# A change to a kernel

A Trainium2 kernel in raw Bass. Each change is traced through the code before it is run; then its result is given, and at the end why.

## The inputs

From the reference program:

~~~python
D_MODEL = 1024
BATCH = 1
SEQ = 512
DEPTH = 1
CHUNK = 64
MIX_WIDTH = D_MODEL
ATTN_WIDTH = MIX_WIDTH // 2
ATTN_HEAD_DIM = 64
ATTN_HEADS = ATTN_WIDTH // ATTN_HEAD_DIM
ATTN_KV_HEADS = max(1, ATTN_HEADS // 4)
ATTN_GROUP = ATTN_HEADS // ATTN_KV_HEADS
WINDOW = 128
WIN_CHUNKS = WINDOW // CHUNK
DN_WIDTH = MIX_WIDTH - ATTN_WIDTH
DN_HEAD_DIM = 128
DN_HEADS = DN_WIDTH // DN_HEAD_DIM
DN_CONV_WIDTH = 4
N_EXPERTS = 32
TOP_K = 4
D_FF = D_MODEL
SWIGLU_LIMIT = 7.0
SWIGLU_ALPHA = 1.702
MOE_BLOCK = 128
NORM_EPS = 1e-6
IN_SIZES = (ATTN_HEADS * ATTN_HEAD_DIM, ATTN_KV_HEADS * ATTN_HEAD_DIM, ATTN_KV_HEADS * ATTN_HEAD_DIM,
            DN_WIDTH, DN_WIDTH, DN_WIDTH, DN_WIDTH, DN_HEADS, DN_HEADS)
IN_WIDTH = sum(IN_SIZES)
IN_SPLITS = tuple(int(s) for s in np.cumsum(IN_SIZES)[:-1])
kernel_name = "hybrid_swa_sink_gdn_moe_block"
_drawn_inputs = setup_inputs
def setup_inputs(seed: int = 0) -> dict:
    key = jax.random.key(seed)
    ks = jax.random.split(key, 18)
    f32 = jnp.float32
    L = DEPTH
    nrm = lambda k, s: jax.random.normal(k, s, f32)
    x = nrm(ks[0], (BATCH, SEQ, D_MODEL))
    norm_mix_w = 1.0 + 0.02 * nrm(ks[1], (L, D_MODEL))
    w_in = nrm(ks[2], (L, D_MODEL, IN_WIDTH)) * D_MODEL ** -0.5
    attn_q_norm_w = 1.0 + 0.02 * nrm(ks[3], (L, ATTN_HEAD_DIM))
    attn_k_norm_w = 1.0 + 0.02 * nrm(ks[4], (L, ATTN_HEAD_DIM))
    attn_sinks = 0.5 * nrm(ks[5], (L, ATTN_HEADS))
    dn_conv_w = nrm(ks[6], (L, DN_CONV_WIDTH, 3 * DN_WIDTH)) * DN_CONV_WIDTH ** -0.5
    dn_a_log = jnp.log(jax.random.uniform(ks[7], (L, DN_HEADS), f32, 1.0, 16.0))
    dt = jnp.exp(jax.random.uniform(ks[8], (L, DN_HEADS), f32, math.log(1e-3), math.log(1e-1)))
    dn_dt_bias = dt + jnp.log(-jnp.expm1(-dt))
    dn_out_norm_w = 1.0 + 0.02 * nrm(ks[9], (L, DN_HEAD_DIM))
    w_out = nrm(ks[10], (L, MIX_WIDTH, D_MODEL)) * MIX_WIDTH ** -0.5
    norm_ffn_w = 1.0 + 0.02 * nrm(ks[11], (L, D_MODEL))
    router_w = nrm(ks[12], (L, D_MODEL, N_EXPERTS)) * D_MODEL ** -0.5
    router_b = 0.01 * nrm(ks[13], (L, N_EXPERTS))
    expert_w_gate_up = nrm(ks[14], (L, N_EXPERTS, D_MODEL, 2 * D_FF)) * D_MODEL ** -0.5
    expert_b_gate_up = 0.01 * nrm(ks[15], (L, N_EXPERTS, 2 * D_FF))
    expert_w_down = nrm(ks[16], (L, N_EXPERTS, D_FF, D_MODEL)) * D_FF ** -0.5
    expert_b_down = 0.01 * nrm(ks[17], (L, N_EXPERTS, D_MODEL))
    return {"x": x, "norm_mix_w": norm_mix_w, "w_in": w_in, "attn_q_norm_w": attn_q_norm_w,
            "attn_k_norm_w": attn_k_norm_w, "attn_sinks": attn_sinks, "dn_conv_w": dn_conv_w,
            "dn_a_log": dn_a_log, "dn_dt_bias": dn_dt_bias, "dn_out_norm_w": dn_out_norm_w,
            "w_out": w_out, "norm_ffn_w": norm_ffn_w, "router_w": router_w, "router_b": router_b,
            "expert_w_gate_up": expert_w_gate_up, "expert_b_gate_up": expert_b_gate_up,
            "expert_w_down": expert_w_down, "expert_b_down": expert_b_down}
def setup_inputs(seed=0):
    import zlib
    import numpy as np
    out = dict(_drawn_inputs(seed))
    spreads = {}
    factors = {'attn_q_norm_w': 5.147,
     'attn_k_norm_w': 6.252,
     'attn_sinks': 8.0,
     'expert_b_gate_up': 8.0,
     'expert_b_down': 8.0,
     'dn_out_norm_w': 2.697,
     'router_b': 3.101}
    for name, (base, spread) in spreads.items():
        noise = np.random.default_rng([zlib.crc32(name.encode()), seed]).standard_normal(out[name].shape)
        drawn = base * np.exp(spread * noise) if base else spread * noise
        out[name] = __import__('jax').numpy.asarray(drawn.astype(out[name].dtype))
    for name, factor in factors.items():
        out[name] = (out[name] * factor).astype(out[name].dtype)
    return out
~~~

## The kernel

This version passes the check below. Parts that the changes do not touch are left out, as marked.

~~~python
from contextlib import ExitStack
import numpy as np
import concourse.bass as bass
from concourse import mybir
from concourse.alu_op_type import AluOpType as ALU
ACT = mybir.ActivationFunctionType
AX = mybir.AxisListType
F32 = mybir.dt.float32
I32 = mybir.dt.int32
U32 = mybir.dt.uint32
P = 128
D = 1024
S = 512
NT = S // P
KD = D // P
# ... lines 16 to 19 left out
HD = 4
NE, TOPK = 32, 4
EPS = 1e-6
BT = 32
MAXB = S * TOPK // BT + NE
QW = 256
HALF = BT // 2
QH = QW // 2
KP = 6
MOST = 20
COLS = S + BT
# ... lines 31 to 39 left out
def hybrid_block(nc, x, norm_mix_w, w_in, qn_w, kn_w, sinks, conv_w, a_log, dt_bias, out_norm_w, w_out,
                 norm_ffn_w, router_w, router_b, w_gu, b_gu, w_dn, b_dn, out):
    ctx = ExitStack()
    with ctx:
# ... lines 44 to 46 left out
        def S_(name):
            if name not in sems:
                sems[name] = ctx.enter_context(nc.semaphore(name))
            return sems[name]
        WE = [sb("W0", 24576), sb("W1", 24576)]
        W0, W1 = WE
        GUW = [w[:, 0:16384].rearrange("p (k n) -> p k n", k=KD) for w in WE]
        DNW = [w[:, 16384:24576].rearrange("p (k n) -> p k n", k=KD) for w in WE]
        ident = sb("ident", P)
        XG = sb("XG", QW)
        XT = sb("XT", 2 * P)
        SIG = sb("SIG", QW)
        AT = sb("AT", 2 * P)
        GUT = sb("GU", 2 * QW)
        GU = GUT[:, :].rearrange("p (g n) -> p g n", g=2)
        BGU = sb("BGU", 2 * QW)
        RAW = sb("RAW", 2 * QH)
        RAWP = [RAW[:, QH * p:QH * p + QH] for p in range(2)]
        HTS = sb("HTS", (KD - KP) * S)[:, :].rearrange("p (k n) -> p k n", k=KD - KP)
        ACC = sb("ACC", KD * COLS)
        ACCV = ACC[:, :].rearrange("p (k n) -> p k n", k=KD)
        YTV = ACCV[:, :, S:COLS]
        LATE = sb("LATE", MAXB + 3 + 2 * NE)
        GATEB = LATE[:, 0:MAXB + 1]
        ORDER = LATE[:, MAXB + 1:MAXB + 1 + NE].bitcast(I32)
        LASTB = LATE[:, MAXB + 1 + NE:MAXB + 2 + 2 * NE].bitcast(I32)
        MARK = LATE[:, MAXB + 2 + 2 * NE:MAXB + 3 + 2 * NE]
        TOK = sb("TOK", 2 * BT, I32)
        GATE = ACCV[:, 0, S:S + NT * TOPK]
        SSH, RSH, FWT = ACCV[:, 1, S:S + 4], ACCV[:, 1, S + 4:S + 8], ACCV[:, 1, S + 8:S + 16]
        SM = ACC[:, 6 * COLS + 96:7 * COLS - BT]
# ... lines 78 to 88 left out
        NGC = small(200, 16)
        EG, EGD, EGL = small(280, 16), small(296, 16), small(312, 16)
        SSK, SCQ2, RSK, SCQ = [small(328 + 16 * i, 16) for i in range(4)]
        SB = small(216, 16)
# ... lines 93 to 98 left out
        UT = W0[:, 4096:8192].rearrange("p (k n) -> p k n", k=KD)
        SL = [W0[:, 8192 + i * KD * SLABW:8192 + (i + 1) * KD * SLABW].rearrange("p (k n) -> p k n", k=KD) for i in range(NSL)]
# ... lines 101 to 115 left out
        CAT = W1[:, 20480:24576].rearrange("p (k n) -> p k n", k=KD)
# ... lines 117 to 122 left out
        B = [dict(VA=OB[:, c, :], KA=slot(W1, 22528 + 512 * c), KAT=slot(W1, 12288 + 512 * c), LT=slot(W1, 14336 + 512 * c),
# ... lines 124 to 141 left out
        ZNW = W0[:, 23856:23984]
# ... lines 143 to 147 left out
        RW = W0[:, 23296:23552].rearrange("p (k n) -> p k n", k=KD)
# ... lines 149 to 153 left out
        RT = W0[:, 20480:22272]
        OH = RT[:, 0:512].rearrange("p (t k e) -> p t k e", t=NT, k=TOPK)
        MASK = RT[:, 512:640].rearrange("p (t e) -> p t e", t=NT)
        IO32 = RT[:, 640:672]
        IOB = RT[:, 800:800 + MAXB + 1]
        ONE32 = RT[:, 900:932]
        STRU = RT[:, 932:1060]
        ONER = RT[:, 1060:1188]
        TOKM = RT[:, 1188:1192]
        PRE = RT[:, 1428:1556].rearrange("p (t e) -> p t e", t=NT)
        BLKI, TPOS, BLK = RT[:, 1196:1212].bitcast(I32), RT[:, 1212:1228], RT[:, 1228:1244]
        RKI = RT[:, 1276:1292].bitcast(I32)
        NBF, BEF, BSF = [RT[:, 1292 + 32 * i:1324 + 32 * i] for i in range(3)]
        NBI = RT[:, 1388:1420].bitcast(I32)
        SEL = AT[:, 0:P].rearrange("p (t m) -> p t m", t=NT)
        RANK0 = RT[:, 1748:1752]
        KEY, K8, KI8 = RT[:, 672:704], RT[:, 704:712], RT[:, 712:720].bitcast(U32)
        FEW, TOTAL = RT[:, 720:721], RT[:, 721:722]
        MOVED, NBZ, AFTER = RT[:, 724:756], RT[:, 764:796], RT[:, 1752:1784]
        GSUM, GREC = RT[:, 1420:1424], RT[:, 1424:1428]
        BASE = RT[:, 1620:1748].rearrange("p (t e) -> p t e", t=NT)
        LISTS = W0[:, 22272:24080]
        OHB = LISTS[:, 0:512].rearrange("p (t k e) -> p t k e", t=NT, k=TOPK)
        B1 = LISTS[:, 0:NT * TOPK * (MAXB + 1)].rearrange("p (t k b) -> p t k b", t=NT, k=TOPK)
# ... lines 178 to 184 stand in the diff
        XTV = XT[:, :].rearrange("p (c f) -> p c f", c=NC)
        ATV = AT[:, :].rearrange("p (c f) -> p c f", c=NC)
        PS = [ctx.enter_context(nc.psum_tensor(f"PS{i}", [P, 512], F32))[:, :] for i in range(2)]
        HTP = ctx.enter_context(nc.psum_tensor("HTP", [P, KP, 512], F32))
        PS += [HTP[:, i, :] for i in range(KP)]
        PSC = HTP[:, 2:4, :]
        PA = PS[0:2]
        TA, TB, AO, XP = PS[2], PS[3], PS[6], PS[7]
        RANKS = PS[0][:, 0:NT * NE].rearrange("p (t e) -> p t e", t=NT)
        COUNT = PS[1][:, 480:480 + NE]
        XSP = PS[1][:, 0:QW]
        LISTL, TOKL, GATEL = [PS[1][0:MAXB + 1, a:b] for a, b in ((256, 320), (256, 288), (288, 320))]
        GATEP = PS[1][:, 320:320 + MAXB + 1]
        LGP = [PS[5][:, 0:NE], PS[4][:, 0:NE]]
        GPS, DPS, YG = PS[0], PS[1][:, 0:QW], PS[1][:, QW:2 * QW]
        DPE = PS[7][:, 0:QW]
        GATED, UP = GU[:, 0, :], GU[:, 1, :]
        ACTV = GATED.rearrange("p (f c) -> p c f", c=NC)
        OP = [W0[:, D * t:D * t + D] for t in range(NT)]
        OPS = [PS[i] for i in (2, 3, 4, 5)]
        def bc(v, n):
            a = v.shape[1]
            return v.rearrange("p (a o) -> p a o", o=1).to_broadcast([P, a, n])
        def bm(v, a):
# ... lines 209 to 215 left out
        def within(i, most, why):
            return i if isinstance(i, int) else nc.s_assert_within(i, 0, most, skip_runtime_bounds_check_because=why)
        def tokens_of(engine, i, first, count):
            at = within(i, MAXB, "no routing gives more than MAXB blocks, and one is gathered behind them")
            row = TOK[i:i + 1, first:first + count] if isinstance(i, int) else bass.at_runtime_partition(TOK[0:1, first:first + count], at)
            return nc.values_load_multi_w_load_instructions(row, engines=[engine], min_val=0, max_val=COLS - 1 if first < BT else S - 1,
                                                            skip_runtime_bounds_check_because="a token, or a column behind the last one")[1]
# ... lines 223 to 227 left out
        def _(sp):
            def gu_bias(e, p):
                for q in range(4):
                    sp.dma_start(RAWP[p][q:P:32, :],
                                 b_gu[e].rearrange("(g j h n) -> g h j n", g=2, j=4, h=2)[q // 2, q % 2]).then_inc(S_(f"bias_in{p}"), 16)
            def dn_bias(e, p):
                for h in range(2):
                    sp.dma_start(RAWP[p][4 + h:P:32, :].rearrange("j (c x) -> j c x", c=4),
                                 b_dn[e].rearrange("(h c j x) -> h j c x", h=2, c=4, j=4)[h]).then_inc(S_(f"bias_in{p}"), 16)
            def gu_part(e, p, parts, through=None):
                for q in parts:
                    if through is not None:
# ... lines 240 to 242 left out
            def dn_part(e, p, parts, through=None):
                for q in parts:
                    if through is not None:
# ... lines 246 to 309 left out
            gu_part(0, 0, [3])
            sp.wait_ge(S_("masks"), 2)
            for p in range(2):
                gu_bias(p, p)
                dn_bias(p, p)
            sp.wait_ge(S_("att_proj"), 2 * NT)
            dn_part(0, 0, [0])
            sp.wait_ge(S_("uw_ps"), 2 * NT)
            gu_part(0, 0, [0])
            sp.wait_ge(S_("kv_ps"), NT - 1)
            gu_part(0, 0, [1])
            sp.wait_ge(S_("vnew"), NT - 1)
            sp.wait_ge(S_("o_ps"), 1)
            gu_part(0, 0, [2])
            sp.wait_ge(S_("o_ps"), NT)
            sp.wait_ge(S_("dn_out"), NT)
            gu_part(1, 1, [3])
            dn_part(1, 1, [0])
            sp.wait_ge(S_("outproj"), 2 * NT)
            gu_part(1, 1, [0])
            dn_part(1, 1, [1])
            sp.wait_ge(S_("hn_ready"), NT)
            sp.wait_ge(S_("ht_ps"), 2 * NT)
            gu_part(1, 1, [2])
            sp.wait_ge(S_("xs_ps"), 1)
# ... lines 335 to 341 stand in the diff
                e = sp.value_load(ORDER[0:1, bass.ds(at, 1)], min_val=0, max_val=NE - 1)
                gu_part(e, p, range(4), through)
                sp.wait_ge(S_("bdn_spread"), through)
                gu_bias(e, p)
                dn_bias(e, p)
                dn_part(e, p, range(2), through)
            with sp.Fori(1, NE // 2) as r:
                reload(2 * r, 0)
                reload(2 * r + 1, 1)
            for t in range(NT):
                sp.wait_ge(S_("op_a"), t + 1)
                sp.dma_start(out[t * P:(t + 1) * P, 0:512], OP[t][:, 0:512]).then_inc(S_("out_done"), 16)
                sp.wait_ge(S_("op_v"), t + 1)
                sp.dma_start(out[t * P:(t + 1) * P, 512:D], OP[t][:, 512:D]).then_inc(S_("out_done"), 16)
            sp.wait_ge(S_("out_done"), 32 * NT)
        @block.gpsimd
        def _(g):
            g.memset(XG[:, :], 0.0).then_inc(S_("p_a"), 1)
            g.memset(ident[:, :], 0.0).then_inc(S_("p_a"), 1)
            g.memset(ONES, 1.0).then_inc(S_("masks"), 1)
            g.memset(RAW[:, :], 0.0).then_inc(S_("masks"), 1)
            g.memset(TRIU, 1.0).then_inc(S_("p_a"), 1)
            g.memset(NEGM, 0.0).then_inc(S_("p_a"), 1)
            g.wait_ge(S_("p_a"), 4)
            g.affine_select(out=ident[:, :], in_=ident[:, :], compare_op=ALU.not_equal, fill=1.0, base=0,
# ... lines 367 to 397 left out
            g.memset(SYT, 0.0).then_inc(S_("t_zero"), 1)
            g.wait_ge(S_("t_zero"), NT + 1)
            g.memset(SYT[:, 0:256:17], 1.0).then_inc(S_("t_zero"), 1)
            q_decayed(3)
            corner_masked(2)
            corner_masked(3)
            g.wait_ge(S_("dn_out"), NT)
            g.memset(PRE[:, 0, :], 0.0).then_inc(S_("consts"), 1)
            g.iota(TOKM, pattern=[[P, NT]], base=-S, channel_multiplier=1, allow_small_or_imprecise_dtypes=True).then_inc(S_("consts"), 1)
            g.iota(IO32, pattern=[[1, 32]], base=0, channel_multiplier=0, allow_small_or_imprecise_dtypes=True).then_inc(S_("consts"), 1)
            g.iota(IOB, pattern=[[1, MAXB + 1]], base=0, channel_multiplier=0, allow_small_or_imprecise_dtypes=True).then_inc(S_("consts"), 1)
            g.memset(ONE32, 1.0).then_inc(S_("consts"), 1)
            g.memset(ONER, 1.0).then_inc(S_("consts"), 1)
            g.memset(STRU, 1.0).then_inc(S_("consts"), 1)
            g.wait_ge(S_("consts"), 7)
            g.affine_select(out=STRU, in_=STRU, compare_op=ALU.is_gt, fill=0.0, base=0,
                            pattern=[[1, P]], channel_multiplier=-1).then_inc(S_("consts"), 1)
            g.wait_ge(S_("mask"), 1)
            g.tensor_copy(PRE[:, 1, :], MASK[:, 0, :]).then_inc(S_("msum"), 1)
            g.wait_ge(S_("mask"), 2)
            g.tensor_tensor(PRE[:, 2, :], MASK[:, 0, :], MASK[:, 1, :], ALU.add).then_inc(S_("msum"), 1)
            g.wait_ge(S_("mask"), 3)
            g.wait_ge(S_("msum"), 2)
            g.tensor_tensor(PRE[:, 3, :], PRE[:, 2, :], MASK[:, 2, :], ALU.add).then_inc(S_("msum"), 1)
# ... lines 422 to 432 stand in the diff
                g.wait_ge(S_("yt_ready"), i + 2)
                if not (isinstance(i, int) and i == 0):
                    g.wait_ge(S_("v_added"), i)
                    g.wait_ge(S_("g_added"), i)
                for m in range(first, BT):
                    col = ACCV[:, :, bass.ds(toks[m - first], 1)]
                    ins = g.tensor_tensor(col, col, YTV[:, :, m:m + 1], ALU.add)
                ins.then_inc(S_("g_added"), 1)
            g.wait_ge(S_("hts"), 2)
            g.wait_ge(S_("tables"), 1)
            gather(1)
            g.wait_ge(S_("tables"), 2)
            ahead = g.value_load(LASTB[0:1, NE:NE + 1], min_val=NE - 3, max_val=MAXB - 3)
            gather(2)
            gather(3)
            add_tokens(0)
            with g.Fori(1, ahead + 1) as i:
                gather(i + 3)
                add_tokens(i)
            with g.Fori(ahead + 1, ahead + 2) as i:
                add_tokens(i)
            with g.Fori(ahead + 2, ahead + 3) as i:
                add_tokens(i, MOST)
        @block.scalar
        def _(a):
# ... lines 458 to 471 left out
            a.activation(AT[:, 0:1], ONES[:, 0:1], ACT.Sqrt)
# ... lines 473 to 519 left out
            def decays(c):
                b = B[c]
                a.wait_ge(S_("dsub"), c + 1)
                for h in range(HD):
                    hs = slice(h * P, (h + 1) * P)
                    ins = a.activation(b["DEC"][:, hs], b["DEC"][:, hs], ACT.Exp, bias=NGC[:, 4 * c + h:4 * c + h + 1])
                ins.then_inc(S_("decay"), 1)
# ... lines 527 to 536 left out
            for i in range(CHU + 2):
# ... lines 538 to 569 left out
                if 10 <= i:
                    hd = i - 10
                    a.wait_ge(S_("st_ps"), 5 + hd)
                    for t in range(NT):
                        ins = a.activation(B[t]["VA"][:, hd * P:(hd + 1) * P], XP[:, t * P:(t + 1) * P], ACT.Copy, scale=SB[:, 4 * t + hd:4 * t + hd + 1])
                    ins.then_inc(S_("tm_evac"), 1)
# ... lines 576 to 595 left out
            for key, factor, count in (("KBEG", EG, NT), ("KTE", EGD, NT - 1)):
                for c in range(count):
                    for h in range(HD):
                        hs = slice(h * P, (h + 1) * P)
                        ins = a.activation(B[c][key][:, hs], B[c]["KA"][:, hs], ACT.Copy, scale=factor[:, 4 * c + h:4 * c + h + 1])
                    ins.then_inc(S_("k_scaled"), 1)
# ... lines 602 to 659 left out
            a.activation(SIG[:, 1:2], ident[:, 0:1], ACT.Exp)
            for k in range(KP, KD):
                a.wait_ge(S_("late_ps"), 1)
                a.activation(HTS[:, k - KP, :], HTP[:, k - 2, :], ACT.Copy).then_inc(S_("hts"), 1)
            a.wait_ge(S_("v_gate"), NT)
            a.activation(GATE[:, :], GATE[:, :], ACT.Exp).then_inc(S_("gexp"), 1)
            a.activation(SIG[:, 0:1], ident[:, 0:1], ACT.Sigmoid)
# ... lines 667 to 669 left out
            def gather(i):
                toks = tokens_of(a.engine, i, BT, BT)
                a.wait_ge(S_("xt_ready"), i)
                for m in range(BT):
                    ins = a.activation(XGK[:, 0:KP, m:m + 1], HTP[:, :, bass.ds(toks[m], 1)], ACT.Copy)
                if not (isinstance(i, int) and i == 1):
                    for m in range(HALF):
                        ins = a.activation(XGK[:, KP:KD, m:m + 1], HTS[:, :, bass.ds(toks[m], 1)], ACT.Copy)
                ins.then_inc(S_("a_gathered"), 1)
            def sigmoid(i):
                a.wait_ge(S_("gate_ready"), i + 1)
                if not (isinstance(i, int) and i == 0):
# ... lines 682 to 684 left out
            a.wait_ge(S_("hts"), 2)
# ... lines 686 to 688 left out
            a.activation(GATEB, GATEP, ACT.Copy).then_inc(S_("lists_done"), 1)
            a.wait_ge(S_("tables"), 2)
            nb = a.value_load(LASTB[0:1, NE - 1:NE], min_val=NE - 1, max_val=MAXB - 1) + 1
# ... lines 692 to 702 left out
        def _(pe):
# ... lines 704 to 706 left out
            def u_transposes(t):
                pe.wait_ge(S_("u_ready"), t + 1)
                for half in range(2):
# ... lines 710 to 712 left out
                    for j in range(4):
                        k = 4 * half + j
                        last = pe.transpose(PS[2 + half][:, j * P:(j + 1) * P], X[:, t, k * P:(k + 1) * P], ident[:, :])
# ... lines 716 to 724 left out
            def tok_unit(n, inside=None):
# ... lines 726 to 732 left out
                for k in range(KD):
                    last = mm(PA[n % 2][:, 0:w], UT[:, k, t * P:(t + 1) * P], SL[s % NSL][:, k, 0:w], k == 0, k == KD - 1)
                    if k == KD // 2 and inside is not None:
# ... lines 736 to 740 left out
            def conv_unit(i):
# ... lines 742 to 745 left out
                for k in range(KD):
                    last = mm(PA[n % 2], SL[s % NSL][:, k, (i % 2) * P:(i % 2) * P + P], UT[:, k, :], k == 0, k == KD - 1)
                last.then_inc(S_("proj_ps"), 1)
            def qk_transposes(t):
# ... lines 750 to 753 left out
                for h in range(4):
                    pe.transpose(TA[:, h * P:(h + 1) * P], q[:, h * P:(h + 1) * P], ident[:, :])
                pe.transpose(TB[:, 0:P], q[:, 512:640], ident[:, :]).then_inc(S_("qk_ps"), 1)
# ... lines 757 to 760 left out
            pe.transpose(XP[:, 0:48], CWR, ident[0:48, 0:48]).then_inc(S_("cw_ps"), 1)
# ... lines 762 to 778 left out
            def turn_keys(c):
# ... lines 780 to 784 left out
                for h in range(HD):
                    last = pe.transpose(PS[4 + c % 2][:, h * P:(h + 1) * P], B[c]["KA"][:, h * P:(h + 1) * P], ident[:, :])
# ... lines 787 to 813 left out
            def turned(i):
# ... lines 815 to 822 left out
                elif 2 <= i:
# ... lines 824 to 833 left out
                    for t in range(NT):
                        last = pe.transpose(XP[:, t * P:(t + 1) * P], ST[u % 2][:, t * P:(t + 1) * P], ident[:, :])
                    last.then_inc(S_("st_ps"), 1)
            for i in range(CHU + 2):
# ... lines 838 to 871 left out
                if 1 <= i <= NCH:
# ... lines 873 to 879 left out
                    for g in range(4):
                        last = pe.transpose(TA[0:k, g * P:(g + 1) * P], PB[n % 2][:, g * P:g * P + k], ident[:, :])
# ... lines 882 to 957 left out
            def dcat(c):
# ... lines 959 to 961 left out
                for h in range(HD):
                    last = pe.transpose(PS[2 + c % 2][:, h * P:(h + 1) * P], OB[:, c, h * P:(h + 1) * P], ident[:, :])
# ... lines 964 to 1015 left out
            def h_transposes(t):
                pe.wait_ge(S_("h_add"), 2 * t + 2)
                pe.wait_ge(S_("dcat"), NT)
                for half in range(2):
                    if t:
                        pe.wait_ge(S_("ht_ready"), 2 * t - 1 + half)
                    for j in range(4):
                        k = 4 * half + j
                        last = pe.transpose(PS[2 + half][:, j * P:(j + 1) * P], H[t][:, k * P:(k + 1) * P], ident[:, :])
                    last.then_inc(S_("ht_ps"), 1)
            def logits(t):
# ... lines 1027 to 1029 left out
                for k in range(KD):
                    last = mm(LGP[t % 2], ACCV[:, k, t * P:(t + 1) * P], RW[:, k, :], k == 0, k == KD - 1)
                last.then_inc(S_("lg_ps"), 1)
            for n in range(2 * NT):
# ... lines 1034 to 1042 left out
                for k in range(4, KD):
                    last = mm(PS[n % 2], CAT[:, k, t * P:(t + 1) * P], WO1[:, k - 4, half * 512:half * 512 + 512], k == 4, k == KD - 1)
# ... lines 1045 to 1054 left out
            def turned_tokens(k, tokens, to):
                for t in tokens:
                    last = pe.transpose(HTP[:, to, t * P:(t + 1) * P], HN[t][:, k:D:KD], ident[:, :])
# ... lines 1058 to 1061 left out
            for k in range(KP, KD):
# ... lines 1063 to 1065 left out
            for k in range(KP, KD):
# ... lines 1067 to 1087 left out
            pe.wait_ge(S_("hts"), 2)
# ... lines 1089 to 1091 left out
            def lists():
                pe.wait_ge(S_("t_ready"), 1)
                pe.wait_ge(S_("tg_ready"), 1)
                for t in range(NT):
                    pe.wait_ge(S_("b1_ready"), t + 1)
                    for k in range(TOPK):
                        at = (t * TOPK + k) * BT
                        last = mm(LISTL.rearrange("b (a m) -> b a m", a=2), B1[:, t, k, :], TG[:, :, at:at + BT],
# ... lines 1100 to 1102 left out
            def gate_up(i, p, rnd, first_of_expert, first):
                pe.wait_ge(S_("xt_ready"), i + 1)
                if not first:
                    pe.wait_ge(S_("gu_evac"), i)
                for k in range(KD):
                    if first_of_expert and k % 2 == 0:
                        pe.wait_ge(S_(f"gu_in{p}{k // 2}"), rnd)
                    for j in range(4):
                        rhs = GUW[p][:, k, :].rearrange("p (g n) -> p g n", g=2)[:, :, j * QW:(j + 1) * QW]
                        last = pe.matmul(GPS[32 * j:32 * j + 32, :].rearrange("p (g n) -> p g n", g=2),
                                         XT[:, 32 * k:32 * k + 32], rhs,
                                         start=(k == 0), stop=(k == KD - 1), tile_position=(0, 32 * j), skip_group_check=True)
                    if k % 2:
                        last.then_inc(S_(f"gu_read{k // 2}" if k < KD - 1 else "gu_ps"), 1)
                    if first and k in between:
                        between[k]()
            def down(i, p, rnd, to=DPS):
                pe.wait_ge(S_("at_ready"), i + 1)
                if to is DPS:
                    pe.wait_ge(S_("yt_ready"), i + 1)
                pe.wait_ge(S_(f"dn_in{p}0"), rnd)
                for k in range(KD):
                    if k == KD // 2:
                        pe.wait_ge(S_(f"dn_in{p}1"), rnd)
                    for j in range(4):
                        rhs = DNW[p][:, k, :].rearrange("p (c q x) -> p q c x", c=KD, q=4)[:, j]
                        last = pe.matmul(to[32 * j:32 * j + 32, :].rearrange("p (c x) -> p c x", c=KD),
                                         AT[:, 32 * k:32 * k + 32], rhs,
                                         start=(k == 0), stop=(k == KD - 1), tile_position=(0, 32 * j), skip_group_check=True)
                    if k == KD // 2 - 1:
                        last.then_inc(S_("dn_read"), 1)
                last.then_inc(S_("d_ps"), 1)
            def more_blocks(e, p, before, rnd, last):
                if last is None:
                    last = pe.value_load(LASTB[0:1, bass.ds(e, 1)], min_val=0, max_val=MAXB - 1)
                with pe.If(last > before + 1):
                    with pe.Fori(before + 2, last + 1) as i:
                        gate_up(i, p, rnd, False, False)
                        down(i - 1, p, rnd)
                return last
            def expert(e, p, before, rnd, prnd, last=None):
                gate_up(before + 1, p, rnd, True, False)
                down(before, 1 - p, prnd)
                return more_blocks(e, p, before, rnd, last)
            gate_up(0, 0, 16, True, True)
            pe.wait_ge(S_("rows4"), 1)
            pe.transpose(GATEP, G4, ident[0:MAXB + 1, 0:MAXB + 1]).then_inc(S_("gl_ps"), 1)
            pe.wait_ge(S_("tables"), 2)
            last = pe.value_load(LASTB[0:1, 0:1], min_val=0, max_val=MAXB - 1)
            with pe.If(last > 0):
                with pe.Fori(1, last + 1) as i:
                    gate_up(i, 0, 16, False, False)
                    down(i - 1, 0, 16)
            with pe.Fori(0, NE // 2 - 1) as r:
                last = pe.value_load(LASTB[0:1, bass.ds(2 * r, 1)], min_val=0, max_val=MAXB - 1)
                last = expert(2 * r + 1, 1, last, (r + 1) * 16, (r + 1) * 16)
                expert(2 * r + 2, 0, last, (r + 2) * 16, (r + 1) * 16)
# ... lines 1160 to 1165 stand in the diff
            pe.wait_ge(S_("v_added"), end + 1)
            pe.wait_ge(S_("g_added"), end + 1)
            for n in range(2 * NT):
                t, half = n // 2, n % 2
                if t >= 2:
                    pe.wait_ge(S_("op_v" if half else "op_a"), t - 1)
                for c in range(4):
                    ins = pe.transpose(OPS[n % 4][:, c * P:(c + 1) * P], ACCV[:, 4 * half + c, t * P:(t + 1) * P], ident[:, :])
                ins.then_inc(S_("op_ps"), 1)
        @block.vector
        def _(v):
            stt, tt, ts = v.scalar_tensor_tensor, v.tensor_tensor, v.tensor_scalar
            chain = [0]
            def link(ins):
                chain[0] += 1
                ins.then_inc(S_("v_chain"), 1)
                v.wait_ge(S_("v_chain"), chain[0])
            v.wait_ge(S_("nw_in"), 16)
            for t in range(NT):
                r = RSX[:, t:t + 1]
                v.wait_ge(S_("ssx"), t + 1)
                ts(SSX[:, t:t + 1], SSX[:, t:t + 1], 1.0 / D, EPS, ALU.mult, ALU.add).then_inc(S_("meansq"), 1)
                v.wait_ge(S_("sqrt"), t + 1)
                link(v.reciprocal(r, r))
# ... lines 1190 to 1212 left out
            for n in range(12, TOKU):
# ... lines 1214 to 1218 left out
                ins = tt(z2, z2, bm(ZNW, 2), ALU.mult)
            ins.then_inc(S_("z_done"), 1)
# ... lines 1221 to 1357 left out
            INV = SYT.rearrange("s (r j) -> s r j", r=16)
            for k in range(15):
# ... lines 1360 to 1362 left out
                ins = tt(INV[:, k + 1:16, 0:w], INV[:, k + 1:16, 0:w], part, ALU.subtract)
                if k < 14:
                    link(ins)
                else:
                    ins.then_inc(S_("sys_done"), 1)
# ... lines 1368 to 1377 left out
            for m in range(len(LEVELS) * NT):
# ... lines 1379 to 1384 left out
                elif lv == 1:
                    for at, to in ((0, 32), (64, 96)):
                        corner = h4(b["T"])[to:to + 32, :, at:at + 32]
                        ins = ts(corner, bank[to:to + 32, 0:HD * 32].rearrange("p (h n) -> p h n", h=HD), -1.0, None, ALU.mult)
                        if at:
                            ins.then_inc(S_("t_upd"), 1)
                        else:
                            link(ins)
                    v.wait_ge(S_("t_upd"), m + 1)
                    for at, to in ((0, 32), (64, 96)):
                        ins = v.transpose(h4(b["U"])[at:at + 32, :, to:to + 32], h4(b["T"])[to:to + 32, :, at:at + 32])
                    ins.then_inc(S_("u_upd"), 1)
# ... lines 1397 to 1404 left out
                v.wait_ge(S_("state"), c)
                link(tt(h4(new), h4(old), bc(EGL[:, 4 * c:4 * c + 4], P), ALU.mult))
            def state_added(c):
                new = STATES[(c + 1) % 2]
                v.wait_ge(S_("kv_ps"), c + 1)
                if c:
                    tt(new, new, PS[5], ALU.add).then_inc(S_("state"), 1)
                else:
                    v.tensor_copy(new, PS[5]).then_inc(S_("state"), 1)
            def new_values(c):
                v.wait_ge(S_("uw"), 2 * c + 1)
                v.wait_ge(S_("ws_ps"), c)
                tt(B[c]["VN"], B[c]["USOL"], PS[7], ALU.subtract).then_inc(S_("vnew"), 1)
            def out_squares(c):
                v.wait_ge(S_("sq_done"), NT + c + 1)
                v.tensor_reduce(SSO[:, 4 * c:4 * c + 4], h4(B[c]["VN"]), AX.X, ALU.add).then_inc(S_("ssq"), 1)
                v.wait_ge(S_("ssq"), NT + c + 1)
                link(tt(SSO[:, 4 * c:4 * c + 4], SSO[:, 4 * c:4 * c + 4], SCQ2[:, 4 * c:4 * c + 4], ALU.mult))
                ts(SSO[:, 4 * c:4 * c + 4], SSO[:, 4 * c:4 * c + 4], 1.0 / P, EPS, ALU.mult, ALU.add).then_inc(S_("meansq"), 1)
            def out_normed(c):
                v.wait_ge(S_("sqrt"), NT + 3 + c)
                link(v.reciprocal(RSO[:, 4 * c:4 * c + 4], RSO[:, 4 * c:4 * c + 4]))
                if c == 0:
                    v.wait_ge(S_("q_root"), 1)
# ... lines 1429 to 1434 stand in the diff
            state_added(1)
            state_scaled(2)
            new_values(2)
            state_added(2)
            out_squares(0)
            new_values(3)
            out_normed(0)
            out_squares(1)
            att_add(6)
            out_normed(1)
            out_squares(2)
            att_add(7)
            out_normed(2)
            out_squares(3)
# ... lines 1449 to 1454 stand in the diff
                v.wait_ge(S_("logits"), t + 1)
                link(v.max(MX8[:, t, :], LG[:, t, :]))
                link(v.max_index(MI8[:, t, :], MX8[:, t, :], LG[:, t, :]))
                link(v.tensor_copy(MIF[:, t, :], MI8[:, t, :]))
                ts(GATE[:, 4 * t:4 * t + 4], MX8[:, t, 0:4], MX8[:, t, 0:1], None, ALU.subtract).then_inc(S_("v_gate"), 1)
                v.wait_ge(S_("consts"), 8)
                link(tt(OH[:, t], bm(IO32, TOPK), bc(MIF[:, t, 0:TOPK], NE), ALU.is_equal))
                v.tensor_reduce(MASK[:, t, :], OH[:, t].rearrange("p k e -> p e k"), AX.X, ALU.add).then_inc(S_("mask"), 1)
            def normed(t):
                stt(out=HN[t], in0=H[t], scalar=RSH[:, t:t + 1], in1=FW, op0=ALU.mult, op1=ALU.mult).then_inc(S_("hn_ready"), 1)
            for t in range(NT):
                for half in range(2):
                    v.wait_ge(S_("outproj"), 2 * t + half + 1)
                    hh = H[t][:, half * 512:half * 512 + 512]
                    tt(hh, hh, PS[half], ALU.add).then_inc(S_("h_add"), 1)
                    if half == 0 and t >= 2:
                        top4(t - 2)
                v.wait_ge(S_("h_add"), 2 * t + 2)
                v.wait_ge(S_("ssh"), t + 1)
                ts(SSH[:, t:t + 1], SSH[:, t:t + 1], 1.0 / D, EPS, ALU.mult, ALU.add).then_inc(S_("meansq"), 1)
                v.wait_ge(S_("sqrt"), 2 * NT + 3 + t)
                link(v.reciprocal(RSH[:, t:t + 1], RSH[:, t:t + 1]))
                normed(t)
            top4(2)
# ... lines 1479 to 1484 left out
            link(ts(NBI, COUNT, float(BT - 1), None, ALU.add))
# ... lines 1486 to 1488 left out
            link(tt(SEL, bm(IO32, NT), bc(RANK0, BT), ALU.is_equal))
            tt(SEL, SEL, MASK[:, :, 0:1].to_broadcast([P, NT, BT]), ALU.mult).then_inc(S_("sel_ready"), 1)
# ... lines 1491 to 1501 left out
            link(stt(out=BASE, in0=bm(BSF, NT), scalar=float(BT), in1=RANKS, op0=ALU.mult, op1=ALU.add))
# ... lines 1503 to 1505 left out
            v.transpose(XTV, XGV).then_inc(S_("xt_ready"), 1)
            with nc.allow_low_precision(reason="one term of each sum is not zero, a whole number below 4096"):
# ... lines 1508 to 1510 left out
            link(stt(out=TPOS, in0=BLK, scalar=-float(BT), in1=RKI, op0=ALU.mult, op1=ALU.add))
            def each(v16):
                return v16.rearrange("p (t k m) -> p t k m", t=NT, m=1).to_broadcast([P, NT, TOPK, BT])
            tt(EQ, IO32.rearrange("p (t k m) -> p t k m", t=1, k=1).to_broadcast([P, NT, TOPK, BT]), each(TPOS), ALU.is_equal).then_inc(S_("eq_ready"), 1)
            v.wait_ge(S_("eq_ready"), 1)
            tt(TGV[1], EQ, each(GATE), ALU.mult).then_inc(S_("tg_ready"), 1)
            for t in range(NT):
                tt(B1[:, t], bm(IOB, TOPK), bc(BLK[:, 4 * t:4 * t + 4], MAXB + 1), ALU.is_equal).then_inc(S_("b1_ready"), 1)
            link(ts(AFTER, IO32, -2.0, FEW, ALU.add, ALU.is_ge))
            link(tt(ORDER[:, 0:NE - 1], IO32[:, 0:NE - 1], AFTER[:, 0:NE - 1], ALU.add))
            link(ts(ORDER[:, NE - 1:NE], FEW, 2.0, None, ALU.add))
            link(tt(AFTER[:, 0:NE - 1], AFTER[:, 0:NE - 1], NBZ[:, 1:NE], ALU.mult))
            link(stt(out=LASTB[:, 0:NE - 1], in0=BEF[:, 0:NE - 1], scalar=-1.0, in1=AFTER[:, 0:NE - 1], op0=ALU.add, op1=ALU.add))
            link(tt(TOTAL, BEF[:, NE - 1:NE], K8[:, 0:1], ALU.subtract))
            link(ts(LASTB[:, NE - 1:NE], TOTAL, -1.0, None, ALU.add))
            link(ts(LASTB[:, NE:NE + 1], TOTAL, -3.0, None, ALU.add))
            v.wait_ge(S_("list_ps"), 1)
            ts(TOK[0:MAXB + 1, BT:2 * BT], TOKL, float(S), float(S - 1), ALU.add, ALU.min).then_inc(S_("tables"), 1)
            link(stt(out=TOKP, in0=TOKL, scalar=0.0, in1=IO32[0:MAXB + 1, :], op0=ALU.is_equal, op1=ALU.mult))
            stt(out=TOK[0:MAXB + 1, 0:BT], in0=TOKL, scalar=float(S), in1=TOKP, op0=ALU.add, op1=ALU.add).then_inc(S_("tables"), 1)
            v.tensor_copy(G4.rearrange("b (j m) -> b j m", j=4), bm(GATEL, 4)).then_inc(S_("rows4"), 1)
            v.wait_ge(S_("tables"), 2)
            def gate_of(i):
                at = within(i, MAXB, "no routing gives more than MAXB blocks")
                return GATEB[:, bass.ds(at, 1)]
            def x_turn(i):
# ... lines 1537 to 1543 stand in the diff
                tt(GU, GPS.rearrange("p (g n) -> p g n", g=2), BGU[:, :].rearrange("p (g n) -> p g n", g=2), ALU.add).then_inc(S_("gu_evac"), 1)
                v.wait_ge(S_("gu_evac"), i + 1)
                ts(GATED, GATED, LIMIT, None, ALU.min).then_inc(S_("gate_ready"), 1)
                x_turn(i + 1)
                ts(UP, UP, LIMIT, -LIMIT, ALU.min, ALU.max)
                v.wait_ge(S_("sig_ready"), i + 1)
                if first:
                    v.wait_ge(S_("lists_done"), 1)
                stt(out=SIG[:, :], in0=SIG[:, :], scalar=gate_of(i), in1=GATED, op0=ALU.mult, op1=ALU.mult).then_inc(S_("glu"), 1)
# ... lines 1553 to 1572 stand in the diff
                    ins = v.stream_shuffle(SIG[:, QH * h:QH * h + QH], RAWP[p], [4 + h] * 32)
                ins.then_inc(S_("bdn_spread"), 1)
                v.wait_ge(S_("bdn_spread"), i + 1)
            def y_evac(i, toks, start=DPS):
                v.wait_ge(S_("d_ps"), i + 2)
                stt(out=YG, in0=SIG[:, :], scalar=gate_of(i), in1=start, op0=ALU.mult, op1=ALU.add).then_inc(S_("y_ready"), 1)
                v.wait_ge(S_("y_ready"), i + 1)
                if not (isinstance(i, int) and i == 0):
                    v.wait_ge(S_("g_added"), i)
                    v.wait_ge(S_("v_added"), i)
                v.transpose(YTV, YG.rearrange("p (k m) -> p k m", k=KD)).then_inc(S_("yt_ready"), 1)
                v.wait_ge(S_("yt_ready"), i + 2)
                for m in range(len(toks)):
# ... lines 1586 to 1593 stand in the diff
                activate(1, 0, False, 0)
            with v.If(last > 1):
# ... lines 1596 to 1608 stand in the diff
                last = expert(2 * r + 1, 1, last, (r + 1) * 16)
                expert(2 * r + 2, 0, last, (r + 2) * 16)
            last = v.value_load(LASTB[0:1, NE - 2:NE - 1], min_val=0, max_val=MAXB - 1)
            end = v.value_load(LASTB[0:1, NE - 1:NE], min_val=0, max_val=MAXB - 1)
            end_toks = tokens_of(v.engine, end, 0, MOST)
            expert(NE - 1, 1, last, NE * 8, end)
            spread_dn_bias(end, 1)
            y_evac(end, end_toks, DPE)
            for t in range(NT):
                v.wait_ge(S_("op_ps"), 2 * t + 2)
                v.tensor_copy(OP[t][:, 512:D], OPS[2 * t % 4 + 1]).then_inc(S_("op_v"), 1)
_INS = ["x", "norm_mix_w", "w_in", "attn_q_norm_w", "attn_k_norm_w", "attn_sinks", "dn_conv_w", "dn_a_log", "dn_dt_bias",
        "dn_out_norm_w", "w_out", "norm_ffn_w", "router_w", "router_b", "expert_w_gate_up", "expert_b_gate_up",
        "expert_w_down", "expert_b_down"]
def kernel(**inputs):
    import numpy as _np
    import concourse.bacc as _bacc
    from concourse import mybir as _mybir
    from concourse.bass_utils import run_bass_kernel_spmd as _run
    nc = _bacc.Bacc("TRN2", target_bir_lowering=False, num_devices=1, dynamic_dma_scratch_size=256)
    arrays, args = {}, []
    for name in _INS:
        a = _np.ascontiguousarray(inputs[name])[0]
        arrays[f"in_{name}"] = a
        args.append(nc.dram_tensor(f"in_{name}", a.shape, _mybir.dt.from_np(a.dtype), kind="ExternalInput").ap())
# ... lines 1634 to 1637 left out
~~~

## The check

Each version is built for the chip and then run in the instruction-level simulator with its race detector on. The run must end, and the outputs must be finite and agree with the reference within bounds. A version can fail by a data race, a semaphore race, a deadlock, NaN or inf, wrong values, a read of memory that it has not written, or a refusal by the build. The simulator fills memory that was never written with NaN and refuses most reads of bytes that still belong to an earlier tile.

## Change 1, to the kernel above

~~~diff
--- before.py
+++ after.py
@@ -178,7 +178,7 @@
         EQ = GUT[:, :].rearrange("p (t k m) -> p t k m", t=NT, k=TOPK)
         TG = W0[:, 20480:24576].rearrange("p (a n) -> p a n", n=NT * TOPK * BT)[:, 0:8:7, :]
         TGV = [TG[:, i, :].rearrange("p (t k m) -> p t k m", t=NT, k=TOPK) for i in range(2)]
-        G4 = LISTS[0:MAXB + 1, 1552:1680]
+        G4 = AT[0:MAXB + 1, 0:P]
         TOKP = KEY[0:MAXB + 1, :]
         XGV = XG[:, :].rearrange("p (f c) -> p c f", c=NC)
         XGK = XG[:, :].rearrange("p (k m) -> p k m", k=KD)
@@ -335,7 +335,7 @@
             sp.wait_ge(S_("d_ps"), 1)
             gu_part(1, 1, [1])
             sp.wait_ge(S_("tables"), 2)
-            sp.wait_ge(S_("lists_done"), 1)
+            sp.wait_ge(S_("rows4"), 1)
             dn_part(0, 0, [1])
             def reload(at, p):
                 through = sp.value_load(LASTB[0:1, bass.ds(at - 2, 1)], min_val=0, max_val=MAXB - 1) + 1
@@ -422,11 +422,10 @@
             g.wait_ge(S_("eq_ready"), 1)
             g.tensor_tensor(TGV[0], EQ, TOKM.rearrange("p (t k m) -> p t k m", k=1, m=1).to_broadcast([P, NT, TOPK, BT]), ALU.mult).then_inc(S_("t_ready"), 1)
             def gather(i):
-                first = 0 if isinstance(i, int) and i == 1 else HALF
-                toks = tokens_of(g.engine, i, BT + first, BT - first)
+                toks = tokens_of(g.engine, i, BT + HALF, HALF)
                 g.wait_ge(S_("xt_ready"), i)
-                for m in range(first, BT):
-                    ins = g.tensor_copy(XGK[:, KP:KD, m:m + 1], HTS[:, :, bass.ds(toks[m - first], 1)])
+                for m in range(HALF):
+                    ins = g.tensor_copy(XGK[:, KP:KD, HALF + m:HALF + m + 1], HTS[:, :, bass.ds(toks[m], 1)])
                 ins.then_inc(S_("g_gathered"), 1)
             def add_tokens(i, first=HALF):
                 toks = tokens_of(g.engine, i, first, BT - first)
@@ -1160,6 +1159,9 @@
             last = pe.value_load(LASTB[0:1, NE - 2:NE - 1], min_val=0, max_val=MAXB - 1)
             end = pe.value_load(LASTB[0:1, NE - 1:NE], min_val=0, max_val=MAXB - 1)
             expert(NE - 1, 1, last, NE * 8, NE * 8, end)
+            pe.wait_ge(S_("a_gathered"), end + 1)
+            for _ in range(6):
+                pe.transpose(PS[6][:, 0:P], ident[:, :], ident[:, :])
             down(end, 1, NE * 8, DPE)
             for _ in range(26):
                 pe.transpose(PS[6][:, 0:P], ident[:, :], ident[:, :])
@@ -1429,6 +1431,13 @@
                 link(tt(RSO[:, 4 * c:4 * c + 4], RSO[:, 4 * c:4 * c + 4], SCQ[:, 4 * c:4 * c + 4], ALU.mult))
                 link(tt(h4(OB[:, c, :]), h4(OB[:, c, :]), bc(RSO[:, 4 * c:4 * c + 4], P), ALU.mult))
                 tt(OB[:, c, :], OB[:, c, :], DZ[:, c, 0:512], ALU.mult).then_inc(S_("dn_out"), 1)
+            def spread_gu_bias(e, p, rnd):
+                v.wait_ge(S_(f"bias_in{p}"), rnd * 6)
+                v.sem_inc(S_("passed"), 1)
+                for q in range(4):
+                    ins = v.stream_shuffle(BGU[:, QH * q:QH * q + QH], RAWP[p], [q] * 32)
+                ins.then_inc(S_("bias_spread"), 1)
+                v.wait_ge(S_("bias_spread"), e + 1)
             state_added(0)
             state_scaled(1)
             new_values(1)
@@ -1449,6 +1458,7 @@
             out_normed(3)
             v.wait_ge(S_("res_in"), 16 * (NT + 4))
             tt(RW, RW, bc(FWT, NE), ALU.mult).then_inc(S_("rw_scaled"), 1)
+            spread_gu_bias(0, 0, 16)
             def top4(t):
                 v.wait_ge(S_("lg_ps"), t + 1)
                 stt(out=LG[:, t, :], in0=LGP[t % 2], scalar=RSH[:, t:t + 1], in1=RB, op0=ALU.mult, op1=ALU.add).then_inc(S_("logits"), 1)
@@ -1537,7 +1547,7 @@
                 v.wait_ge(S_("a_gathered"), i)
                 v.wait_ge(S_("g_gathered"), i)
                 v.tensor_copy(XT[:, :], XG[:, :]).then_inc(S_("xt_ready"), 1)
-            def activate(i, p, first, before_p=None):
+            def activate(i, p, first, before_p=None, turn_first=False):
                 v.wait_ge(S_("gu_ps"), i + 1)
                 if not first:
                     v.wait_ge(S_("at_ready"), i)
@@ -1553,20 +1563,17 @@
                 v.wait_ge(S_("glu"), i + 1)
                 stt(out=GATED, in0=UP, scalar=1.0, in1=SIG[:, :], op0=ALU.add, op1=ALU.mult).then_inc(S_("act_ready"), 1)
                 v.wait_ge(S_("act_ready"), i + 1)
-                if not first:
+                def prepare():
                     spread_dn_bias(i - 1, before_p)
-                    toks = tokens_of(v.engine, i - 1, 0, HALF)
+                    return tokens_of(v.engine, i - 1, 0, HALF)
+                if not first and not turn_first:
+                    toks = prepare()
                 v.wait_ge(S_("d_ps"), i + 1)
                 v.transpose(ATV, ACTV).then_inc(S_("at_ready"), 1)
+                if turn_first:
+                    toks = prepare()
                 if not first:
                     y_evac(i - 1, toks)
-            def spread_gu_bias(e, p, rnd):
-                v.wait_ge(S_(f"bias_in{p}"), rnd * 6)
-                v.sem_inc(S_("passed"), 1)
-                for q in range(4):
-                    ins = v.stream_shuffle(BGU[:, QH * q:QH * q + QH], RAWP[p], [q] * 32)
-                ins.then_inc(S_("bias_spread"), 1)
-                v.wait_ge(S_("bias_spread"), e + 1)
             def spread_dn_bias(i, p):
                 v.sem_inc(S_("passed"), 1)
                 for h in range(2):
@@ -1586,8 +1593,13 @@
                     col = ACCV[:, :, bass.ds(toks[m], 1)]
                     ins = tt(col, col, YTV[:, :, m:m + 1], ALU.add)
                 ins.then_inc(S_("v_added"), 1)
+            toks = tokens_of(v.engine, 1, BT, HALF)
+            v.wait_ge(S_("hts"), 2)
+            v.wait_ge(S_("xt_ready"), 1)
+            for m in range(HALF):
+                ins = v.tensor_copy(XGK[:, KP:KD, m:m + 1], HTS[:, :, bass.ds(toks[m], 1)])
+            link(ins)
             v.memset(MARK, 0.0).then_inc(S_("yt_ready"), 1)
-            spread_gu_bias(0, 0, 16)
             activate(0, 0, True)
             last = v.value_load(LASTB[0:1, 0:1], min_val=0, max_val=MAXB - 1)
             with v.If(last > 0):
@@ -1596,13 +1608,14 @@
                 with v.Fori(2, last + 1) as i:
                     activate(i, 0, False, 0)
             def expert(e, p, before, rnd, last=None):
+                turn_first = last is not None
                 spread_gu_bias(e, p, rnd)
-                activate(before + 1, p, False, 1 - p)
+                activate(before + 1, p, False, 1 - p, turn_first)
                 if last is None:
                     last = v.value_load(LASTB[0:1, bass.ds(e, 1)], min_val=0, max_val=MAXB - 1)
                 with v.If(last > before + 1):
                     with v.Fori(before + 2, last + 1) as i:
-                        activate(i, p, False, p)
+                        activate(i, p, False, p, turn_first)
                 return last
             with v.Fori(0, NE // 2 - 1) as r:
                 last = v.value_load(LASTB[0:1, bass.ds(2 * r, 1)], min_val=0, max_val=MAXB - 1)
~~~

### Trace

1. Hunks in order.
 - `G4` moves from `LISTS[0:97, 1552:1680]` (in W0) to `AT[0:97, 0:128]`; MAXB = 64 + 32 = 96.
 - sp waits `rows4` instead of `lists_done` before `dn_part(0, 0, [1])`.
 - gpsimd `gather` always takes columns 16..31, block 1 included.
 - PE gets `wait_ge(a_gathered, end + 1)` and six transposes into PS[6] before `down(end, …, DPE)`.
 - `spread_gu_bias` is defined earlier, and its call for expert 0 moves up behind `rw_scaled`; it touches BGU, RAWP[0], `bias_in0`, `passed`, `bias_spread`.
 - `activate` gains `turn_first`, which puts the AT transpose before `spread_dn_bias` and the token loads.
 - vector copies block 1's columns 0..15 of k 6..7 from HTS into XG.
 - the last expert sets `turn_first`, in its extra-block loop too.

2. G4 in AT, against what came before. AT[:, 0:128] also holds SEL, which vector writes before `sel_ready`. Could PE still be reading SEL when `v.tensor_copy(G4…)` runs? The lines that consume SEL are left out; its shape, 32 columns per token tile, fits PE's selection product into XSP. `gate_up(0…)` waits `xt_ready` ≥ 1, which comes after XSP has been used, and `lists()` runs as a hook inside that gate_up. Vector waits `list_ps` ≥ 1 before the TOK lines, and those precede the G4 copy. The Trainium skill's TensorE page says matmuls start and complete in program order, so `list_ps` also covers the earlier SEL reads.

3. G4 against what comes after. PE reads it in `pe.transpose(GATEP, G4, ident[0:97, 0:97])` behind `rows4` ≥ 1: [97,128] to [128,97], legal shapes, start partition 0. The next writer of AT is `v.transpose(ATV, ACTV)` in `activate(0, 0, True)`. Its waits `gu_ps` ≥ 1 and `d_ps` ≥ 1 do not by themselves cover the G4 transpose, which PE issues after gate_up(0). But the same call runs `if first: v.wait_ge(S_("lists_done"), 1)` before the SIG product. `lists_done` comes from scalar's `a.activation(GATEB, GATEP…)`, whose input is that transpose's result. Its `gl_ps` wait would be in left-out lines that are unchanged. The overwrite is therefore behind the read.

4. `dn_part(0, 0, [1])` fills DNW[0] for k 4..7, W0[20480:24576]. This range holds RT, LISTS, B1 and both TG rows.
 - PE's reads of B1 and TG end before `list_ps`, hence before `tables`.
 - gpsimd's product into TGV[0] ends before `t_ready`, which `lists()` waits for.
 - vector's last uses are TOKP (RT[672:704]) and IO32, read by the stt that raises `tables` to 2; the sp line `wait_ge(S_("tables"), 2)` is retained.
 - ORDER and LASTB are in LATE, and the ops reading RT for them are linked.
 
 The only W0 reader after `tables` = 2 was the old G4. It is in AT now, and GATEL is PSUM. So dropping `lists_done` exposes nothing in the printed lines.

5. Block 1 gather, by column. XGK is (k, m), column 32k + m. Scalar's `gather(1)` writes k 0..5, m 0..31, and skips its HTS loop for i = 1. gpsimd writes k 6..7, m 16..31, from TOK[1, 48:64]. Vector writes k 6..7, m 0..15, from TOK[1, 32:48]. All 256 columns are covered once, disjointly. For later i, scalar does HTS m 0..15 and gpsimd m 16..31, as before. The token bound S − 1 applies since first ≥ BT, and the TOK entries are clamped by `ALU.min` to S − 1.

6. Ordering of the vector copies. TOK: `v.wait_ge(S_("tables"), 2)` stands before them. HTS: `wait_ge(hts, 2)` follows scalar's two copies. XG: `wait_ge(xt_ready, 1)` follows the transpose that reads XG for block 0. Is `link(ins)` on only the sixteenth copy enough? Vector is strict FIFO by the Trainium skill's TensorE page, and the reader is vector's own `x_turn(1)`, behind this wait. `x_turn(1)` also waits `a_gathered` ≥ 1 and `g_gathered` ≥ 1. None of these waits depends on a later vector instruction: `hts` comes from PE's late transposes, before the lists. No cycle forms.

7. Early `spread_gu_bias(0, 0, 16)`. It waits `bias_in0` ≥ 96: four `gu_bias` and two `dn_bias` DMAs at 16 each. sp issues them after `masks` ≥ 2 and before its `att_proj` wait, so they need nothing vector does afterwards. RAW is fully written, since the memset covers the rows no DMA fills. BGU has its own allocation, and no printed line uses it otherwise; whether a left-out line borrows it cannot be told. The `bias_spread` target is still 1 for e = 0, and expert 1 still waits for 2. The refill of RAWP[0] in `reload` remains behind `bdn_spread`, later in vector order. The function is defined ahead of both uses.

8. PE's new wait. Scalar's HTP reads cover PS[2..7], so transposes into PS[6] could collide with a gather. Gathers are for blocks 1..end+1, so the count reaches end + 1, which `x_turn(end + 1)` already demands. `gather(end + 1)` waits `xt_ready` ≥ end + 1, from `x_turn(end)` in `activate(end − 1)`. With end = 60: activate(59) raises `xt_ready` to 61, scalar gathers 61, `a_gathered` = 61. By then PE has issued gate_up(60) and down(59), so nothing before the wait is owed by PE. Does gather(61) depend on down(60)? Its printed wait is only `xt_ready`. After the wait no gather's HTP read remains; PS[6] has no later reader, and ident is constant.

9. `turn_first`, activate(i). The transpose waits `d_ps` ≥ i + 1, meaning down(i − 1) is finished with AT. `spread_dn_bias(i − 1)` then overwrites SIG, whose last reader, the stt into GATED, is closed by `wait_ge(act_ready, i + 1)`. `bdn_spread` goes to i, as awaited, and `y_evac(i − 1)` follows with tokens loaded. Scalar's sigmoid(i + 1) needs `gate_ready` i + 2, which vector raises only after this `y_evac` has waited `y_ready`.

10. Does an earlier `at_ready` let PE into a bank vector is using? For an ordinary down, `if to is DPS: pe.wait_ge(yt_ready, i + 1)` holds PE off PS[1] until `y_evac(i − 1)` has read DPS and YG. For i = end the output is PS[7], while vector is in PS[1]. In the extra-block loop gate_up(i + 1) writes PS[0], after `gu_evac` ≥ i + 1. After the loop, `spread_dn_bias(end, 1)` and `y_evac(end…, DPE)` wait `d_ps` ≥ end + 2.

11. Weighing. No certain or possible fault was found. The riskiest new access is G4 in AT, overwritten by activate(0)'s transpose; `v.wait_ge(S_("lists_done"), 1)` closes it. Next is PS[6] against scalar's gathers, closed by `a_gathered` ≥ end + 1. What remains is left-out uses of AT or BGU. The version is expected to pass.

Verdict before the run: it passes the check (chance of passing: 87 in 100).

### Result

The version passed the check. It also gave the right result on a Trainium2 chip.

## Why change 1 passed

A near version failed with a data race:

~~~text
PsumBankConflict: PSUM bank conflict (core 0): PE WRITE(HTP) and the earlier Activation READ(HTP) both use PSUM bank 6, partitions 0-31, and nothing orders them: the earlier instruction is Activation instruction #4195 and engine PE is only synchronized with Activation instructions through #4163.
Prior Instruction I-2639 : ACT Activation out=[dt.float32@XG_set+31:[[256, 128], [32, 6]]] in=[dt.float32@HTP_set:R[Activation_tmp_2637][[3072, 128], [512, 6]], 0, 1, 0] func=ActivationFunctionType.Copy 
[cut]
~~~

From that version to this one:

~~~diff
--- before.py
+++ after.py
@@ -1160,4 +1160,5 @@
             end = pe.value_load(LASTB[0:1, NE - 1:NE], min_val=0, max_val=MAXB - 1)
             expert(NE - 1, 1, last, NE * 8, NE * 8, end)
+            pe.wait_ge(S_("a_gathered"), end + 1)
             for _ in range(6):
                 pe.transpose(PS[6][:, 0:P], ident[:, :], ident[:, :])
~~~

The easiest break was PE's added block of six `pe.transpose(PS[6][:, 0:P], ident[:, :], ident[:, :])`. `PS += [HTP[:, i, :] for i in range(KP)]` makes PS[6] the slice `HTP[:, 4, :]`, which the message calls bank 6. Scalar's `gather` reads all six HTP slices in each of its 32 HTP copies.

Before those six, PE's waits, `xt_ready` end + 1 and `at_ready` end among them, cover `gather(end)`, not `gather(end + 1)`. `pe.wait_ge(S_("a_gathered"), end + 1)` covers that last gather.

The near version lacks exactly this line. Its message names a PE write against an Activation read into `XG_set+31`, that is m = 31, the last HTP copy of a gather. PE was synchronized through #4163, and 4195 − 4163 = 32, the number of HTP copies in one gather; the gather is likely `gather(end + 1)`.

In the starting kernel the 26 transposes into PS[6] stand behind `down(end, 1, NE * 8, DPE)`. That waits `at_ready` end + 1, raised after `x_turn(end + 1)` has waited `a_gathered`. The new six stand ahead of that.

The rule is in the message and the Trainium skill's PSUM page: a PE write and a ScalarE read of one bank and quadrant must be ordered.

The trace in hindsight. No step that the verdict rests on proved false, but two details are wrong. Step 4 has `IO32` read by the stt that raises `tables` to 2; the linked stt ahead of it, which writes TOKP, reads it, and the order still holds. Step 10 has `spread_dn_bias(end, 1)` wait for `d_ps`; only `y_evac` does, and the spread writes SIG, which needs no such wait. Step 8 decided it: it put PS[6] inside HTP, counted gathers to end + 1, showed with end = 60 that `gather(61)` needs only `xt_ready` 61, so the wait neither leaves a read open nor hangs. Step 11 ranked G4 in AT above this place; the near run shows PS[6] was the live risk, while G4 is closed by `lists_done`. Steps 2 and 3 leaned on left-out lines for `sel_ready`, `list_ps` and `gl_ps`, step 4 for other readers of W0, step 7 for other uses of BGU, and step 8 for scalar's gather loop. The pass, and the chip's right result, settle those doubts for this input; other routings are not run.

To carry over. When filler PE transposes are put into a PSUM bank that another engine still gathers from, find the last read of that bank and check that PE has waited for it at the new place, since a later instruction's wait may be what protected the old one.
